# A change to a kernel

A Trainium2 kernel in Tile for eight cores. Each change is traced through the code before it is run; then its result is given, and at the end why.

## The inputs

From the reference program:

~~~python
D_MODEL = 1024
BATCH = 1
SEQ = 512
DEPTH = 1
MIX_WIDTH = D_MODEL
HEAD_DIM = 64
A_WIDTH = D_MODEL // 4
B_WIDTH = D_MODEL // 2
C_WIDTH = D_MODEL // 4
A_HEADS = A_WIDTH // HEAD_DIM
B_HEADS = B_WIDTH // HEAD_DIM
C_GROUPS = C_WIDTH // HEAD_DIM
IN_COLS = 2 * A_WIDTH + 3 * B_WIDTH + 2 * C_WIDTH
CHUNK = 128
MOBA_BLOCK = 256
MOBA_TOPK = 3
Q_BLK = 64
CONV_WIDTH = 31
MEM_LEN = 256
X_HEADS = 4
X_HEAD_DIM = D_MODEL // X_HEADS
D_FF = 4 * D_MODEL
EPS = 1e-6
kernel_name = "hymba_style_gmlp_moba_conformer_hybrid"
_drawn_inputs = setup_float32
def setup_float32(seed: int = 0) -> dict:
    key = jax.random.key(0)
    ks = jax.random.split(key, 24)
    f32 = jnp.float32
    L = DEPTH
    def nrm(k, shape, scale):
        return jax.random.normal(k, shape, f32) * scale
    def gain(k, shape):
        return 1.0 + 0.05 * jax.random.normal(k, shape, f32)
    return {
        "x": nrm(ks[0], (BATCH, SEQ, D_MODEL), 1.0),
        "mem": nrm(ks[1], (BATCH, MEM_LEN, D_MODEL), 1.0),
        "pre_mix_g": gain(ks[2], (L, D_MODEL)),
        "w_in": nrm(ks[3], (L, D_MODEL, IN_COLS), D_MODEL ** -0.5),
        "gate_ln_g": gain(ks[4], (L, A_WIDTH)),
        "gate_ln_b": nrm(ks[5], (L, A_WIDTH), 0.02),
        "w_s": nrm(ks[6], (L, A_HEADS, CHUNK, CHUNK), CHUNK ** -0.5),
        "b_s": nrm(ks[7], (L, A_HEADS, CHUNK), 0.02),
        "w_dw": nrm(ks[8], (L, CONV_WIDTH, C_WIDTH), CONV_WIDTH ** -0.5),
        "b_dw": nrm(ks[9], (L, C_WIDTH), 0.02),
        "conv_gn_g": gain(ks[10], (L, C_WIDTH)),
        "conv_gn_b": nrm(ks[11], (L, C_WIDTH), 0.02),
        "w_out": nrm(ks[12], (L, MIX_WIDTH, D_MODEL), MIX_WIDTH ** -0.5),
        "post_mix_g": gain(ks[13], (L, D_MODEL)),
        "pre_x_g": gain(ks[14], (L, D_MODEL)),
        "mem_g": gain(ks[15], (L, D_MODEL)),
        "w_xq": nrm(ks[16], (L, D_MODEL, D_MODEL), D_MODEL ** -0.5),
        "w_xkv": nrm(ks[17], (L, D_MODEL, 2 * D_MODEL), D_MODEL ** -0.5),
        "w_xo": nrm(ks[18], (L, D_MODEL, D_MODEL), D_MODEL ** -0.5),
        "post_x_g": gain(ks[19], (L, D_MODEL)),
        "pre_ffn_g": gain(ks[20], (L, D_MODEL)),
        "w_ff1": nrm(ks[21], (L, D_MODEL, D_FF), D_MODEL ** -0.5),
        "w_ff2": nrm(ks[22], (L, D_FF, D_MODEL), D_FF ** -0.5),
        "post_ffn_g": gain(ks[23], (L, D_MODEL)),
    }
def setup_float32(seed=0):
    import zlib
    import numpy as np
    out = dict(_drawn_inputs(seed))
    spreads = {}
    factors = {'gate_ln_g': 3.277, 'gate_ln_b': 6.839, 'b_s': 5.301, 'b_dw': 2.715, 'conv_gn_b': 5.599}
    for name, (base, spread) in spreads.items():
        noise = np.random.default_rng([zlib.crc32(name.encode()), seed]).standard_normal(out[name].shape)
        drawn = base * np.exp(spread * noise) if base else spread * noise
        out[name] = __import__('jax').numpy.asarray(drawn.astype(out[name].dtype))
    for name, factor in factors.items():
        out[name] = (out[name] * factor).astype(out[name].dtype)
    return out
def setup_inputs():
    return {k: jnp.asarray(v).astype(jnp.bfloat16) for k, v in setup_float32(0).items()}
~~~

## The kernel

This version passes the check below. Parts that the changes do not touch are left out, as marked.

~~~python
import numpy as np
import ml_dtypes
from concourse import bass, mybir
AXES = ("core_a", "core_b", "hbm")
G8 = [list(range(8))]
NEG = -1.0e30
EPS = 1e-6
def input_shard_spec():
    return {
        "w_ff1": (None, None, AXES),
        "w_ff2": (None, AXES, None),
    }
def _consts():
    bf = ml_dtypes.bfloat16
    i = np.arange(128)
    eye = np.eye(128)
    mask_q = np.where(i[None, :] <= i[:, None], 0.0, NEG)
    mask_k = np.where(i[:, None] <= i[None, :], 0.0, NEG)
    ones = np.ones((128, 128))
    mean = np.full((128, 128), 2.0 ** -10)
    blk64 = (i[:, None] // 64 == i[None, :] // 64) / 64.0
    blk8 = (i[:, None] // 8 == i[None, :] // 8) / 1024.0
    tril = (i[:, None] <= i[None, :]).astype(np.float64)
# ... lines 24 to 34 left out
    perm = np.zeros((8, 128, 128))
# ... lines 36 to 49 left out
def kernel(tc, ins, outs):
    nc = tc.nc
    bf = mybir.dt.bfloat16
    f32 = mybir.dt.float32
    AL = mybir.AluOpType
    AF = mybir.ActivationFunctionType
    ET = mybir.EngineType
    X = mybir.AxisListType.X
    V, S, T, P, Y = nc.vector, nc.scalar, nc.tensor, nc.gpsimd, nc.sync
# ... lines 59 to 68 left out
    def gate(later, earlier):
        tc.add_manual_dep(later.ins, earlier.ins.name,
                          mybir.DependencyInfo(mybir.DependencyClass.Sync, mybir.DependencyReason.DATA), reason="load order")
    with tc.sbuf_pool(name="sb", bufs=1) as sb, tc.sbuf_pool(name="wk", bufs=2) as wk, \
            tc.psum_pool(name="ps", bufs=1) as ps:
        def t(shape, dt, name):
            return sb.tile(shape, dt, name=name)
        def bank(name, shape=None):
            return ps.tile(shape or [128, 512], f32, tag="p", bufs=7, name=name)
        bsa = t([128, 8, 24], f32, "bsa")
# ... lines 79 to 82 left out
        oa = [t([128, 1024], bf, f"oa{c}") for c in range(4)]
        landing = [bsa, yall, kv, *x2a, *part, *oa]
        with tc.manual_schedule(engines={ET.PE, ET.Activation, ET.DVE, ET.SP, ET.Pool}), \
                tc.collective(replica_groups=G8, shared_outs=[b[:] for b in landing], sems=len(landing)) as cc:
            def exchange(dst, dst_ap, src_ap, **kw):
                j = next(n for n, b in enumerate(landing) if b is dst)
                inc = cc.remote_dma_broadcast_einops(dst_ap, src_ap, remote_sem=cc.sems[j], **kw)
                cc.wait_inc(cc.sems[j], inc, acquire=[dst[:]])
# ... lines 91 to 96 left out
            V.memset(warm[:], 0.0)
            V.memset(cvec[:], 0.0)
            V.memset(vecs[:], 0.0)
            S.dma_start(out=ca[:].rearrange("p a b -> p (a b)"), in_=c_ca[:, :])
            for i in (1, 3):
                S.dma_start(out=xt[i][:], in_=x_d[128 * i:128 * i + 128, :])
            S.preload_act_table_set("natural_log_exp_and_others")
            vec0 = t([8, 128], bf, "vec0")
            Y.dma_start(out=xt[0][:], in_=x_d[0:128, :])
# ... lines 106 to 121 left out
            cb = t([128, 8, 128], bf, "cb")
            mask_q, mask_k, mean_m, cen64, blk64, blk8, tril, sel = [cb[:, j, :] for j in range(8)]
            sele = t([128, 32], bf, "sele")
            Y.dma_start(out=cb[:].rearrange("p a b -> p (a b)"), in_=c_cb[:, :])
            for n, name in enumerate(["pre_mix_g", "post_mix_g", "pre_x_g", "mem_g", "post_x_g", "pre_ffn_g", "post_ffn_g"]):
                Y.dma_start(out=vecs[8 * n:8 * n + 8, :], in_=ins[name][0].rearrange("(k p) -> k p", p=128))
            qT = t([128, 512], bf, "qT")
            kT = t([128, 512], bf, "kT")
            Y.dma_start(out=qT[64:128, :], in_=c_qaug[:, :])
            Y.dma_start(out=kT[64:128, :], in_=c_kaug[ds(pid, 1), :, :].rearrange("a p t -> (a p) t"))
            xown = t([64, 1024], bf, "xown")
            Y.dma_start(out=xown[:], in_=x_d[ds(pid * 64, 64), :])
# ... lines 134 to 144 left out
            bs = t([128, 1], bf, "bs")
            P.dma_start(out=bs[:], in_=ins["b_s"][0][ds(qgrp, 1), :].rearrange("a t -> t a"))
            lng = t([128, 32], bf, "lng")
            lnb = t([128, 32], bf, "lnb")
            P.dma_start(out=lng[:], in_=ins["gate_ln_g"][0:1, ds(qid * 32, 32)].broadcast_to([128, 32]))
            P.dma_start(out=lnb[:], in_=ins["gate_ln_b"][0:1, ds(qid * 32, 32)].broadcast_to([128, 32]))
            wm = ps.tile([128, 512], f32, tag="w", bufs=1, name="wm")
            def heat(n):
                for _ in range(n):
                    T.matmul(wm[:], lhsT=warm[:, 0:128], rhs=warm[:], start=True, stop=True)
# ... lines 155 to 162 left out
            def x_stat(i):
                junk = wk.tile([128, 1024], bf, name="junk")
                acc = ss[i // 2][:, i % 2:i % 2 + 1]
                if i % 2 == 0:
                    V.scalar_tensor_tensor(junk[:], xt[i][:], 2.0 ** -10, xt[i][:], op0=AL.mult, op1=AL.mult, accum_out=acc)
                else:
                    S.activation(junk[:], xt[i][:], AF.Square, scale=1.0 / 32, accum_out=acc)
            def x_rstd(j):
                S.activation(ss[j][:], ss[j][:], AF.Ln, bias=EPS)
                S.activation(ss[j][:], ss[j][:], AF.Exp, scale=-0.5)
                for i in range(2):
                    V.tensor_scalar(dgr[2 * j + i][:], eye, ss[j][:, i:i + 1], None, op0=AL.mult)
            tr = {}
            def x_tr(i):
                pa, pb = bank("tr0"), bank("tr1")
                for k in range(8):
                    T.matmul((pa if k < 4 else pb)[:, 128 * (k % 4):128 * (k % 4) + 128], lhsT=xt[i][:, 128 * k:128 * k + 128],
                             rhs=dgr[i][:], start=(k % 4 == 0), stop=(k % 4 == 3), skip_group_check=True)
                tr[i] = pa, pb
            def x_out(i, h, by, ks=range(4)):
                c = slice(128 * i, 128 * i + 128)
                p = tr[i][h]
                if by is S:
                    for k in ks:
                        S.activation(hT[:, 4 * h + k, c], p[:, 128 * k:128 * k + 128], AF.Copy, scale=gmix[:, 4 * h + k:4 * h + k + 1])
                elif by is P:
                    S.activation(hT[:, 4 * h:4 * h + 4, c], p[:].rearrange("p (k t) -> p k t", k=4), AF.Copy)
                    P.tensor_tensor(hT[:, 4 * h:4 * h + 4, c], hT[:, 4 * h:4 * h + 4, c],
                                    gmix[:, 4 * h:4 * h + 4].unsqueeze(2).broadcast_to([128, 4, 128]), op=AL.mult)
                else:
                    lo, n = ks[0], len(ks)
                    by.tensor_tensor(hT[:, 4 * h + lo:4 * h + lo + n, c], p[:, 128 * lo:128 * (lo + n)].rearrange("p (k t) -> p k t", k=n),
                                     gmix[:, 4 * h + lo:4 * h + lo + n].unsqueeze(2).broadcast_to([128, n, 128]), op=AL.mult)
            va = bank("va")
            def va_mm(i):
                for k in range(8):
                    T.matmul(va[:, 128 * i:128 * i + 128], lhsT=hT[:, k, 128 * i:128 * i + 128], rhs=wva[:, k, :],
                             start=(i == 0 and k == 0), stop=(i == 3 and k == 7), skip_group_check=True)
            x_stat(0)
            x_stat(1)
            V.tensor_copy(gmix[:], gp0[:])
            x_rstd(0)
# ... lines 205 to 207 left out
            heat(1)
            x_tr(1)
            x_out(0, 1, P)
            x_out(0, 0, V)
            x_rstd(1)
            S.preload_act_table_set("gelu_and_others")
            heat(2)
            x_out(1, 0, V)
            x_tr(2)
            x_out(1, 1, P)
            x_out(2, 1, S)
            va_mm(0)
            x_tr(3)
            x_out(2, 0, V)
            x_out(3, 0, V)
            x_out(3, 1, V)
            va_mm(1)
            cps = bank("cps", [128, 32])
            T.matmul(cps[:, 0:32], lhsT=cvec[:], rhs=sele[:, 0:32], start=True, stop=True)
            va_mm(2)
            va_mm(3)
            va3 = va[:].rearrange("p (i c) -> p i c", i=4)
            vu = t([128, 4, 64], bf, "vu")
            S.activation(vu[:], va3[:, :, 64:128], AF.Gelu)
            vaug = t([128, 4, 128], bf, "vaug")
            P.memset(vaug[:], 1.0)
            bst = t([128, 4, 6], f32, "bst")
            for i in range(4):
                last_bn = V.bn_stats(bst[:, i, :], vu[:, i, 0:32])
            exchange(bsa, bsa[:], bst[:].rearrange("p a b -> p (a b)"), repeat="R p f -> S p R f")
            V.tensor_copy(vaug[:, :, 0:64], va3[:, :, 0:64])
            wkv = t([128, 8, 256], bf, "wkv")
# ... lines 240 to 248 left out
                rr = slice(4 * h, 4 * h + 4)
                for dst, src in ((wo[0:64, rr], wob[:, rr]), (wo[64:96, rr], woa[:, rr]), (wo[96:128, rr], woc[:, rr])):
                    Y.dma_start(out=dst, in_=src)
            wxq = t([128, 8, 1024], bf, "wxq")
            w_xq = ins["w_xq"][0].rearrange("(k p) c -> p k c", p=128)
            Y.dma_start(out=wxq[:, 0:3], in_=w_xq[:, 0:3])
            ag = bank("ag")
            for k in range(8):
                T.matmul(ag[:], lhsT=wag[:, k, :], rhs=hT[:, k, :], start=(k == 0), stop=(k == 7))
            wcol = t([128, 16], f32, "wcol")
            V.tensor_copy(wcol[:], cps[:, 0:16])
            wcb = t([128, 4], bf, "wcb")
            P.memset(wcb[:], 0.0)
            V.tensor_copy(wcb[0:64, 0:3], cps[0:64, 16:19])
            cw = t([128, 16, 64], bf, "cw")
            P.tensor_tensor(cw[:], perm[:, 0:64].unsqueeze(1).broadcast_to([128, 16, 64]),
                            wcol[:].unsqueeze(2).broadcast_to([128, 16, 64]), op=AL.mult)
            mss = t([128, 2], f32, "mss")
            mjunk = [wk.tile([128, 1024], bf, name="junk") for j in range(2)]
            V.scalar_tensor_tensor(mjunk[1][:], mem[:, 1, :], 2.0 ** -10, mem[:, 1, :], op0=AL.mult, op1=AL.mult, accum_out=mss[:, 1:2])
            S.activation(mjunk[0][:], mem[:, 0, :], AF.Square, scale=1.0 / 32, accum_out=mss[:, 0:1])
            th = t([64, 512], f32, "th")
            S.activation(th[:], ag[64:128, :], AF.Tanh, scale=0.5)
            S.preload_act_table_set("natural_log_exp_and_others")
            qp = [bank("qp", [128, 256]) for h in range(2)]
            for h in range(2):
                for k in range(8):
                    T.matmul(qp[h][:], lhsT=wqk[:, k, :], rhs=hT[:, k, 256 * h:256 * h + 256], start=(k == 0), stop=(k == 7))
            y2 = t([128, 544], bf, "y2")
            P.memset(y2[:], 0.0)
            V.scalar_tensor_tensor(y2[0:64, 32:544], th[:], 1.0, ag[0:64, :], op0=AL.add, op1=AL.mult)
            gps = bank("gps", [128, 64])
            T.matmul(gps[:], lhsT=vecs[:], rhs=eye[:, 0:64], start=True, stop=True)
            cps2 = bank("cps2", [128, 4])
            T.matmul(cps2[:, 0:4], lhsT=perm[:], rhs=wcb[:], start=True, stop=True)
            wps = bank("wps", [128, 128])
            T.matmul(wps[:], lhsT=ws[:], rhs=eye, start=True, stop=True)
            V.tensor_copy(kT[0:64, 0:256], qp[0][64:128, :])
            S.activation(qT[0:64, 0:256], qp[0][0:64, :], AF.Copy)
            V.tensor_copy(y2[64:128, 31:543], y2[0:64, 32:544])
            S.activation(qT[0:64, 256:512], qp[1][0:64, :], AF.Copy)
            V.tensor_copy(kT[0:64, 256:512], qp[1][64:128, :])
            gnc = t([128, 4], f32, "gnc")
            V.tensor_copy(gnc[:], cps2[:, 0:4])
            gc = t([128, 64], f32, "gc")
            S.activation(gc[:], gps[:], AF.Copy)
            g_pm, g_px, g_mem, g_pox, g_pf = [gc[:, 8 * n:8 * n + 8] for n in range(1, 6)]
            yT = t([128, 512], bf, "yT")
            att = {}
            def att_s(i):
                c = slice(128 * i, 128 * i + 128)
                n = 128 * (i + 1)
                sp = bank("sp")
                T.matmul(sp[:, 0:n], lhsT=qT[:, c], rhs=kT[:, 0:n], start=True, stop=False, skip_group_check=True)
                T.matmul(sp[:, c], lhsT=eye, rhs=mask_q, start=False, stop=True, skip_group_check=True)
                mx = wk.tile([128, 1], f32, name="mx")
                V.reduce_max(mx[:], sp[:, 0:n], axis=X)
                dg = wk.tile([128, 128], bf, name="dg")
                V.tensor_scalar(dg[:], eye, mx[:], -1.0, op0=AL.mult, op1=AL.mult)
                att[i] = dg
            def att_t(i):
                c = slice(128 * i, 128 * i + 128)
                n = 128 * (i + 1)
                dg = att[i]
                tp = bank("tp")
                for j in range(i + 1):
                    T.matmul(tp[:, 128 * j:128 * j + 128], lhsT=kT[:, 128 * j:128 * j + 128], rhs=qT[:, c], start=(j == 0), stop=False,
                             skip_group_check=True)
                T.matmul(tp[:, c], lhsT=eye, rhs=mask_k, start=False, stop=False, skip_group_check=True)
                T.matmul(tp[:, 0:n].rearrange("p (j q) -> p j q", q=128), lhsT=ones, rhs=dg[:].unsqueeze(1).broadcast_to([128, i + 1, 128]),
                         start=False, stop=True, skip_group_check=True)
                pT = wk.tile([128, 512], bf, name="pT")
                S.activation(pT[:, 0:n], tp[:, 0:n], AF.Exp, scale=0.125)
                att[i] = pT
            def att_v(i):
                pT = att[i]
                op = bank("op", [128, 128])
                for j in range(i + 1):
                    T.matmul(op[:], lhsT=vaug[:, j, :], rhs=pT[:, 128 * j:128 * j + 128], start=(j == 0), stop=(j == i))
                lr = wk.tile([64, 128], f32, name="lr")
                S.activation(lr[:], op[64:128, :], AF.Ln)
                S.activation(lr[:], lr[:], AF.Exp, scale=-1.0)
                att[i] = op, lr
            def att_o(i):
                c = slice(128 * i, 128 * i + 128)
                op, lr = att[i]
                return V.tensor_tensor(yT[0:64, c], op[0:64, :], lr[:], op=AL.mult)
            cv = bank("cv", [128, 256])
            def conv(lo, hi):
                for m in range(lo, hi):
                    for hf in range(2):
                        T.matmul(cv[64 * hf:64 * hf + 64, :], lhsT=cw[:, m, :], rhs=y2[:, 256 * hf + 2 * m + 2:256 * hf + 2 * m + 258],
                                 start=(m == 0), stop=(m == 15), tile_position=(0, 64 * hf))
            mT = t([128, 8, 256], bf, "mT")
            def mem_tr(j, hk, on_act):
                mp = bank("mp")
                for k in range(4):
                    T.matmul(mp[:, 128 * k:128 * k + 128], lhsT=mem[:, j, 512 * hk + 128 * k:512 * hk + 128 * k + 128], rhs=eye,
                             start=(k == 0), stop=(k == 3), skip_group_check=True)
                dst = mT[:, 4 * hk:4 * hk + 4, 128 * j:128 * j + 128]
                src = mp[:].rearrange("p (k t) -> p k t", k=4)
                if on_act:
                    S.activation(dst, src, AF.Copy)
                else:
                    V.tensor_copy(dst, src)
            def fold_mem(h):
                c = slice(128 * h, 128 * h + 128)
                P.tensor_tensor(wkv[:, :, c], wkv[:, :, c], g_mem.unsqueeze(2).broadcast_to([128, 8, 128]), op=AL.mult)
            att_s(0)
            att_s(1)
            mem_tr(0, 0, True)
            mem_tr(0, 1, True)
            fold_mem(0)
            conv(0, 4)
            att_s(2)
            att_t(0)
            conv(4, 8)
            att_t(1)
            att_s(3)
            mv = t([128, 4, 2], f32, "mv")
            bsa4 = bsa[:].rearrange("p r (i s) -> p i r s", i=4)
            bsr = t([128, 4, 48], f32, "bsr")
            V.tensor_copy(bsr[:].rearrange("p i (r s) -> p i r s", r=8), bsa4)
            for i in range(4):
                V.bn_aggr(mv[:, i, :], bsr[:, i, :])
            conv(8, 16)
            att_t(2)
            c1 = t([128, 256], bf, "c1")
            S.activation(c1[:], cv[:], AF.Identity, bias=gnc[:, 0:1])
            rsa = t([128, 4], f32, "rsa")
            S.activation(rsa[:], mv[:, :, 1], AF.Ln, bias=EPS)
            S.activation(rsa[:], rsa[:], AF.Exp, scale=-0.5)
            att_v(0)
            mu = bank("mu", [128, 256])
            T.matmul(mu[:], lhsT=cen64, rhs=c1[:], start=True, stop=True)
            sqc = t([128, 256], bf, "sqc")
            S.activation(sqc[:], mu[:], AF.Square)
            vl = t([128, 4, 32], f32, "vl")
            V.tensor_tensor(vl[:], vu[:, :, 0:32], mv[:, :, 0:1].broadcast_to([128, 4, 32]), op=AL.subtract)
            V.tensor_tensor(vl[:], vl[:], rsa[:].unsqueeze(2).broadcast_to([128, 4, 32]), op=AL.mult)
            vlb = t([128, 4, 32], bf, "vlb")
            P.tensor_tensor(vl[:], vl[:], lng[:].unsqueeze(1).broadcast_to([128, 4, 32]), op=AL.mult)
            P.tensor_tensor(vlb[:], vl[:], lnb[:].unsqueeze(1).broadcast_to([128, 4, 32]), op=AL.add)
            fold_mem(1)
            wsT = t([128, 128], bf, "wsT")
            V.tensor_tensor(wsT[:], wps[:], tril, op=AL.mult)
            att_t(3)
            att_v(1)
            vr = bank("vr", [128, 256])
            T.matmul(vr[:], lhsT=blk64, rhs=sqc[:], start=True, stop=True)
            att_o(0)
            att_o(1)
            rsc = t([128, 256], f32, "rsc")
            S.activation(rsc[:], vr[:], AF.Ln, bias=EPS)
            S.activation(rsc[:], rsc[:], AF.Exp, scale=-0.5)
            xc = t([128, 256], f32, "xc")
            V.tensor_tensor(xc[:], mu[:], rsc[:], op=AL.mult)
            V.tensor_scalar(xc[:], xc[:], gnc[:, 1:2], gnc[:, 2:3], op0=AL.mult, op1=AL.add)
            zc = t([128, 256], f32, "zc")
            V.tensor_scalar(zc[:], xc[:], -40.0, None, op0=AL.max)
            att_v(2)
            mxp = bank("mxp", [128, 128])
            T.matmul(mxp[:], lhsT=wsT[:], rhs=vlb[:].rearrange("p a b -> p (a b)"), start=True, stop=True)
            ya = t([128, 4, 32], bf, "ya")
            V.scalar_tensor_tensor(ya[:], mxp[:].rearrange("p (a b) -> p a b", a=4), bs[:], vu[:, :, 32:64], op0=AL.add, op1=AL.mult)
            S.activation(zc[:], zc[:], AF.Exp, scale=-1.0)
            S.activation(zc[:], zc[:], AF.Ln, bias=1.0)
            S.activation(zc[:], zc[:], AF.Exp, scale=-1.0)
            att_v(3)
            att_o(2)
            yap = bank("yap", [32, 512])
            for i in range(4):
                T.matmul(yap[:, 128 * i:128 * i + 128], lhsT=ya[:, i, :], rhs=eye, start=(i == 0), stop=(i == 3), skip_group_check=True)
            for hf in range(2):
                V.tensor_tensor(yT[96:128, 256 * hf:256 * hf + 256], xc[64 * hf:64 * hf + 32, :], zc[64 * hf:64 * hf + 32, :], op=AL.mult)
            S.activation(yT[64:96, :], yap[:], AF.Copy)
            last_y = att_o(3)
            exchange(yall, yall[:], yT[:], rearrange="R p (S t) -> S p R t")
            gate(Y.dma_start(out=wxq[:, 3:8], in_=w_xq[:, 3:8]), last_y)
            mem_tr(1, 0, False)
            mem_tr(1, 1, True)
            g1x = t([128, 8], f32, "g1x")
            V.tensor_tensor(g1x[:], g_pm, g_px, op=AL.mult)
            g2f = t([128, 8], f32, "g2f")
            V.tensor_tensor(g2f[:], g_pox, g_pf, op=AL.mult)
            def b8(col, n=64):
                return col.unsqueeze(2).broadcast_to([128, 8, n])
# ... lines 436 to 446 left out
            for j in range(2):
                V.tensor_scalar(dm[:, j, :], eye, mss[:, j:j + 1], None, op0=AL.mult)
            kvs = t([128, 512], bf, "kvs")
            rmb = t([128, 256], f32, "rmb")
            def keys():
                rmp = bank("rmp", [128, 256])
                T.matmul(rmp[:], lhsT=ones, rhs=dm[:].rearrange("p a b -> p (a b)"), start=True, stop=True)
                S.activation(rmb[:], rmp[:], AF.Copy)
                kp = bank("kp", [128, 256])
                for k in range(8):
                    T.matmul(kp[:], lhsT=wkv[:, k, 0:128], rhs=mT[:, k, :], start=(k == 0), stop=(k == 7))
                return kp
            def keys_out(kp):
                V.tensor_tensor(kvs[:, 0:256], kp[:], rmb[:], op=AL.mult)
            def values():
                vp = bank("vp", [128, 256])
                for j in range(2):
                    for k in range(8):
                        T.matmul(vp[:, 128 * j:128 * j + 128], lhsT=mT[:, k, 128 * j:128 * j + 128], rhs=wkv[:, k, 128:256],
                                 start=(j == 0 and k == 0), stop=(j == 1 and k == 7), skip_group_check=True)
                for j in range(2):
                    last = S.activation(kvs[:, 256 + 128 * j:384 + 128 * j], vp[:, 128 * j:128 * j + 128], AF.Copy, scale=mss[:, j:j + 1])
                return last
            def proj(w, rhs, name):
                yps = [bank(name, [128, 4, 64]) for h in range(2)]
                for h in range(2):
                    for r in range(8):
                        for m in range(4):
                            T.matmul(yps[h][:, m, :], lhsT=w[:, r, 512 * h + 128 * m:512 * h + 128 * m + 128], rhs=rhs[r // 4][:, r % 4, :],
                                     start=(r == 0 and m == 0), stop=(r == 7 and m == 3), skip_group_check=True)
                return yps
            def b4(col, h):
                return col[:, 4 * h:4 * h + 4].unsqueeze(2).broadcast_to([128, 4, 64])
            def post_norm(yps, gcomb, xgres, name, done, fill, gpost):
                sq = wk.tile([128, 8, 64], bf, name="sq")
                t1 = [wk.tile([128, 4, 64], bf, name=f"t1{h}") for h in range(2)]
                t2 = wk.tile([128, 8, 64], bf, name="t2")
                for h in range(2):
                    S.activation(sq[:, 4 * h:4 * h + 4], yps[h][:], AF.Square)
                    V.tensor_tensor(t1[h][:], yps[h][:], b4(gcomb, h), op=AL.mult)
                fill(0)
                V.tensor_tensor(t2[:, 0:4], yps[0][:], b4(gpost, 0), op=AL.mult)
                sp_ = bank("ssp", [128, 64])
                for k in range(8):
                    T.matmul(sp_[:], lhsT=mean_m, rhs=sq[:, k, :], start=(k == 0), stop=(k == 7))
                r = wk.tile([128, 64], f32, name="r")
                S.activation(r[:], sp_[:], AF.Ln, bias=EPS)
                rb = wk.tile([128, 64], bf, name="rb")
                S.activation(rb[:], r[:], AF.Exp, scale=-0.5)
                og = [t([128, 4, 64], bf, f"{name}{h}") for h in range(2)]
                for h in range(2):
                    V.tensor_tensor(t1[h][:], t1[h][:], rb[:].unsqueeze(1).broadcast_to([128, 4, 64]), op=AL.mult)
                    made = V.tensor_tensor(og[h][:], t1[h][:], xgres[:, 4 * h:4 * h + 4], op=AL.add)
                    done(og[h], h, made)
                fill(1)
                V.tensor_tensor(t2[:, 4:8], yps[1][:], b4(gpost, 1), op=AL.mult)
                return og, rb, t2
            def plain_norm(t2, rb, xres, name):
                oo = t([128, 8, 64], bf, name)
                V.tensor_tensor(t2[:], t2[:], rb[:].unsqueeze(1).broadcast_to([128, 8, 64]), op=AL.mult)
                V.tensor_tensor(oo[:], t2[:], xres, op=AL.add)
                return oo
            kp = keys()
            keys_out(kp)
            last_kv = values()
            heat(1)
            yp = proj(wo, (yall[:, 0:4], yall[:, 4:8]), "yp")
            x1g, rb1, t2x = post_norm(yp, g1x[:], xg, "x1g", lambda *_: None, lambda n: heat(1), g_pm)
            exchange(kv, kv[:], kvs[:], repeat="R p f -> S p R f")
            wxo = t([128, 8, 1024], bf, "wxo")
            w_xo = ins["w_xo"][0].rearrange("(k p) c -> p k c", p=128)
            for h in range(2):
                gate(Y.dma_start(out=wxo[:, 4 * h:4 * h + 4], in_=w_xo[:, 4 * h:4 * h + 4]), last_kv)
# ... lines 520 to 582 left out
            def send_x2(og, h, made):
                last_x2.append(made)
                exchange(x2a[h], x2a[h][:].rearrange("p r k t -> p r (k t)"), og[:].rearrange("p k t -> p (k t)"),
                         repeat="R p f -> S p R f")
# ... lines 587 to 602 left out
            for c in range(4):
                j2 = wk.tile([128, 128], bf, name="j2")
# ... lines 605 to 621 left out
            for m in range(4):
                rl = wk.tile([128, 512], bf, name="rl")
# ... lines 624 to 626 left out
            f2p, pcs, fins = {}, {}, {}
            def ff2(c, ms):
                if c not in f2p:
                    f2p[c] = [bank("f2p") for nh in range(2)]
                for m in ms:
                    for nh in range(2):
                        T.matmul(f2p[c][nh][:], lhsT=f1[:, m, 128 * c:128 * c + 128], rhs=wf2[:, m, 512 * nh:512 * nh + 512],
                                 start=(m == 0), stop=(m == 3))
            def ff2_out(c):
                pc = wk.tile([128, 1024], bf, name="pc")
                V.tensor_copy(pc[:, 0:512], f2p[c][0][:])
                S.activation(pc[:, 512:1024], f2p[c][1][:], AF.Copy)
                exchange(part[c], part[c][:], pc[:].rearrange("p (g e) -> p g e", g=8), rearrange="R (S t) g e -> S (t g) R e")
            def fin_sum(c):
                fs = bank("fs", [128, 128])
                for r in range(8):
                    T.matmul(fs[:], lhsT=eye, rhs=part[c][:, r, :], start=(r == 0), stop=(r == 7))
                j3 = wk.tile([128, 128], bf, name="j2")
                fss = wk.tile([128, 1], f32, name="fss")
                S.activation(j3[:], fs[:], AF.Square, accum_out=fss[:])
                fsb = wk.tile([128, 1], bf, name="fsb")
                V.tensor_copy(fsb[:], fss[:])
                fg = wk.tile([128, 128], f32, name="fg")
                V.tensor_tensor(fg[:], fs[:], g3[:], op=AL.mult)
                fins[c] = fsb, fg
            def fin(c):
                fsb, fg = fins[c]
                fm = bank("fm", [128, 2])
                T.matmul(fm[:, 0:1], lhsT=blk8, rhs=fsb[:], start=True, stop=True)
                fr = wk.tile([128, 1], f32, name="fr")
                S.activation(fr[:], fm[:, 0:1], AF.Ln, bias=e2[:, c:c + 1])
                S.activation(fr[:], fr[:], AF.Exp, scale=-0.5)
                fo = wk.tile([128, 128], bf, name="fo")
                V.scalar_tensor_tensor(fo[:], fg[:], fr[:], x2f[:, c, :], op0=AL.mult, op1=AL.add)
                exchange(oa[c], oa[c][:].rearrange("p (g e) -> p g e", g=8), fo[:],
                         repeat="R (t g) e -> S (R t) g e", sizes={"t": 16, "g": 8})
            def store(c):
                Y.dma_start(out=outs[0][0].rearrange("(r c t) d -> c r t d", r=8, c=4)[c], in_=oa[c][:])
            for c in range(2):
                ff2(c, range(4))
                ff2_out(c)
            for c in (2, 3):
                ff2(c, (0, 1))
                fin_sum(c - 2)
                ff2(c, (2,))
                fin(c - 2)
                ff2(c, (3,))
                ff2_out(c)
            store(0)
            fin_sum(2)
            fin(2)
            store(1)
            fin_sum(3)
            fin(3)
# ... lines 681 to 683 left out
~~~

## The check

Each version is built for the chip and then run in the instruction-level simulator with its race detector on. The run must end, and the outputs must be finite and agree with the reference within bounds. A version can fail by a data race, a semaphore race, a deadlock, NaN or inf, wrong values, a read of memory that it has not written, or a refusal by the build. The simulator fills memory that was never written with NaN and refuses most reads of bytes that still belong to an earlier tile. Tile gives a tile its slot at its first write; tiles of one tag take their slots in the order in which the code first writes them, while other ready work may be reordered; a deadlock over slots is found when the kernel is built.

## Change 1, to the kernel above

~~~diff
--- before.py
+++ after.py
@@ -97,6 +97,12 @@
             V.memset(warm[:], 0.0)
             V.memset(cvec[:], 0.0)
             V.memset(vecs[:], 0.0)
+            y2 = t([128, 544], bf, "y2")
+            V.memset(y2[:], 0.0)
+            vaug = t([128, 4, 128], bf, "vaug")
+            V.memset(vaug[:], 1.0)
+            wcb = t([128, 4], bf, "wcb")
+            V.memset(wcb[:], 0.0)
             S.dma_start(out=ca[:].rearrange("p a b -> p (a b)"), in_=c_ca[:, :])
             for i in (1, 3):
                 S.dma_start(out=xt[i][:], in_=x_d[128 * i:128 * i + 128, :])
@@ -123,8 +129,6 @@
             mask_q, mask_k, mean_m, cen64, blk64, blk8, tril, sel = [cb[:, j, :] for j in range(8)]
             sele = t([128, 32], bf, "sele")
             Y.dma_start(out=cb[:].rearrange("p a b -> p (a b)"), in_=c_cb[:, :])
-            for n, name in enumerate(["pre_mix_g", "post_mix_g", "pre_x_g", "mem_g", "post_x_g", "pre_ffn_g", "post_ffn_g"]):
-                Y.dma_start(out=vecs[8 * n:8 * n + 8, :], in_=ins[name][0].rearrange("(k p) -> k p", p=128))
             qT = t([128, 512], bf, "qT")
             kT = t([128, 512], bf, "kT")
             Y.dma_start(out=qT[64:128, :], in_=c_qaug[:, :])
@@ -147,6 +151,8 @@
             lng = t([128, 32], bf, "lng")
             lnb = t([128, 32], bf, "lnb")
             P.dma_start(out=lng[:], in_=ins["gate_ln_g"][0:1, ds(qid * 32, 32)].broadcast_to([128, 32]))
+            vecm = t([8, 128], bf, "vecm")
+            P.dma_start(out=vecm[:], in_=ins["mem_g"][0].rearrange("(k p) -> k p", p=128))
             P.dma_start(out=lnb[:], in_=ins["gate_ln_b"][0:1, ds(qid * 32, 32)].broadcast_to([128, 32]))
             wm = ps.tile([128, 512], f32, tag="w", bufs=1, name="wm")
             def heat(n):
@@ -198,6 +204,15 @@
                 for k in range(8):
                     T.matmul(va[:, 128 * i:128 * i + 128], lhsT=hT[:, k, 128 * i:128 * i + 128], rhs=wva[:, k, :],
                              start=(i == 0 and k == 0), stop=(i == 3 and k == 7), skip_group_check=True)
+            ag = [bank("ag", [128, 256]) for h in range(2)]
+            th = t([64, 2, 256], f32, "th")
+            def ag_mm(h):
+                for k in range(8):
+                    T.matmul(ag[h][:], lhsT=wag[:, k, :], rhs=hT[:, k, 256 * h:256 * h + 256], start=(k == 0), stop=(k == 7))
+            def gated(h):
+                c = 256 * h
+                V.scalar_tensor_tensor(y2[0:64, 32 + c:288 + c], th[:, h, :], 1.0, ag[h][0:64, :], op0=AL.add, op1=AL.mult)
+                V.tensor_copy(y2[64:128, 31 + c:287 + c], y2[0:64, 32 + c:288 + c])
             x_stat(0)
             x_stat(1)
             V.tensor_copy(gmix[:], gp0[:])
@@ -210,27 +225,36 @@
             x_out(0, 1, P)
             x_out(0, 0, V)
             x_rstd(1)
-            S.preload_act_table_set("gelu_and_others")
+            x_out(1, 1, P)
             heat(2)
             x_out(1, 0, V)
             x_tr(2)
-            x_out(1, 1, P)
             x_out(2, 1, S)
+            x_out(2, 0, V)
+            x_tr(3)
+            x_out(3, 0, V)
+            x_out(3, 1, V, range(0, 2))
+            x_out(3, 1, S, range(2, 4))
+            S.preload_act_table_set("gelu_and_others")
             va_mm(0)
-            x_tr(3)
-            x_out(2, 0, V)
-            x_out(3, 0, V)
-            x_out(3, 1, V)
-            va_mm(1)
             cps = bank("cps", [128, 32])
             T.matmul(cps[:, 0:32], lhsT=cvec[:], rhs=sele[:, 0:32], start=True, stop=True)
+            wcol = t([128, 16], f32, "wcol")
+            V.tensor_copy(wcol[:], cps[:, 0:16])
+            V.tensor_copy(wcb[0:64, 0:3], cps[0:64, 16:19])
+            cw = t([128, 16, 64], bf, "cw")
+            P.tensor_tensor(cw[:], perm[:, 0:64].unsqueeze(1).broadcast_to([128, 16, 64]),
+                            wcol[:].unsqueeze(2).broadcast_to([128, 16, 64]), op=AL.mult)
+            va_mm(1)
+            ag_mm(0)
             va_mm(2)
             va_mm(3)
             va3 = va[:].rearrange("p (i c) -> p i c", i=4)
+            S.activation(th[:, 0, :], ag[0][64:128, :], AF.Tanh, scale=0.5)
             vu = t([128, 4, 64], bf, "vu")
             S.activation(vu[:], va3[:, :, 64:128], AF.Gelu)
-            vaug = t([128, 4, 128], bf, "vaug")
-            P.memset(vaug[:], 1.0)
+            gated(0)
+            ag_mm(1)
             bst = t([128, 4, 6], f32, "bst")
             for i in range(4):
                 last_bn = V.bn_stats(bst[:, i, :], vu[:, i, 0:32])
@@ -249,50 +273,34 @@
                 rr = slice(4 * h, 4 * h + 4)
                 for dst, src in ((wo[0:64, rr], wob[:, rr]), (wo[64:96, rr], woa[:, rr]), (wo[96:128, rr], woc[:, rr])):
                     Y.dma_start(out=dst, in_=src)
+            for n, name in enumerate(["pre_mix_g", "post_mix_g", "pre_x_g", "mem_g", "post_x_g", "pre_ffn_g", "post_ffn_g"]):
+                Y.dma_start(out=vecs[8 * n:8 * n + 8, :], in_=ins[name][0].rearrange("(k p) -> k p", p=128))
             wxq = t([128, 8, 1024], bf, "wxq")
             w_xq = ins["w_xq"][0].rearrange("(k p) c -> p k c", p=128)
-            Y.dma_start(out=wxq[:, 0:3], in_=w_xq[:, 0:3])
-            ag = bank("ag")
-            for k in range(8):
-                T.matmul(ag[:], lhsT=wag[:, k, :], rhs=hT[:, k, :], start=(k == 0), stop=(k == 7))
-            wcol = t([128, 16], f32, "wcol")
-            V.tensor_copy(wcol[:], cps[:, 0:16])
-            wcb = t([128, 4], bf, "wcb")
-            P.memset(wcb[:], 0.0)
-            V.tensor_copy(wcb[0:64, 0:3], cps[0:64, 16:19])
-            cw = t([128, 16, 64], bf, "cw")
-            P.tensor_tensor(cw[:], perm[:, 0:64].unsqueeze(1).broadcast_to([128, 16, 64]),
-                            wcol[:].unsqueeze(2).broadcast_to([128, 16, 64]), op=AL.mult)
-            mss = t([128, 2], f32, "mss")
-            mjunk = [wk.tile([128, 1024], bf, name="junk") for j in range(2)]
-            V.scalar_tensor_tensor(mjunk[1][:], mem[:, 1, :], 2.0 ** -10, mem[:, 1, :], op0=AL.mult, op1=AL.mult, accum_out=mss[:, 1:2])
-            S.activation(mjunk[0][:], mem[:, 0, :], AF.Square, scale=1.0 / 32, accum_out=mss[:, 0:1])
-            th = t([64, 512], f32, "th")
-            S.activation(th[:], ag[64:128, :], AF.Tanh, scale=0.5)
+            Y.dma_start(out=wxq[:, 0:2], in_=w_xq[:, 0:2])
+            S.activation(th[:, 1, :], ag[1][64:128, :], AF.Tanh, scale=0.5)
             S.preload_act_table_set("natural_log_exp_and_others")
             qp = [bank("qp", [128, 256]) for h in range(2)]
             for h in range(2):
                 for k in range(8):
                     T.matmul(qp[h][:], lhsT=wqk[:, k, :], rhs=hT[:, k, 256 * h:256 * h + 256], start=(k == 0), stop=(k == 7))
-            y2 = t([128, 544], bf, "y2")
-            P.memset(y2[:], 0.0)
-            V.scalar_tensor_tensor(y2[0:64, 32:544], th[:], 1.0, ag[0:64, :], op0=AL.add, op1=AL.mult)
-            gps = bank("gps", [128, 64])
-            T.matmul(gps[:], lhsT=vecs[:], rhs=eye[:, 0:64], start=True, stop=True)
+            gated(1)
+            gps0 = bank("gps0", [128, 8])
+            T.matmul(gps0[:], lhsT=vecm[:], rhs=eye[0:8, 0:8], start=True, stop=True)
+            g_mem = t([128, 8], f32, "g_mem")
+            V.tensor_copy(g_mem[:], gps0[:])
             cps2 = bank("cps2", [128, 4])
             T.matmul(cps2[:, 0:4], lhsT=perm[:], rhs=wcb[:], start=True, stop=True)
             wps = bank("wps", [128, 128])
             T.matmul(wps[:], lhsT=ws[:], rhs=eye, start=True, stop=True)
             V.tensor_copy(kT[0:64, 0:256], qp[0][64:128, :])
             S.activation(qT[0:64, 0:256], qp[0][0:64, :], AF.Copy)
-            V.tensor_copy(y2[64:128, 31:543], y2[0:64, 32:544])
-            S.activation(qT[0:64, 256:512], qp[1][0:64, :], AF.Copy)
-            V.tensor_copy(kT[0:64, 256:512], qp[1][64:128, :])
             gnc = t([128, 4], f32, "gnc")
             V.tensor_copy(gnc[:], cps2[:, 0:4])
-            gc = t([128, 64], f32, "gc")
-            S.activation(gc[:], gps[:], AF.Copy)
-            g_pm, g_px, g_mem, g_pox, g_pf = [gc[:, 8 * n:8 * n + 8] for n in range(1, 6)]
+            wsT = t([128, 128], bf, "wsT")
+            V.tensor_tensor(wsT[:], wps[:], tril, op=AL.mult)
+            V.tensor_copy(kT[0:64, 256:512], qp[1][64:128, :])
+            S.activation(qT[0:64, 256:512], qp[1][0:64, :], AF.Copy)
             yT = t([128, 512], bf, "yT")
             att = {}
             def att_s(i):
@@ -301,9 +309,9 @@
                 sp = bank("sp")
                 T.matmul(sp[:, 0:n], lhsT=qT[:, c], rhs=kT[:, 0:n], start=True, stop=False, skip_group_check=True)
                 T.matmul(sp[:, c], lhsT=eye, rhs=mask_q, start=False, stop=True, skip_group_check=True)
-                mx = wk.tile([128, 1], f32, name="mx")
+                mx = t([128, 1], f32, f"mx{i}")
                 V.reduce_max(mx[:], sp[:, 0:n], axis=X)
-                dg = wk.tile([128, 128], bf, name="dg")
+                dg = t([128, 128], bf, f"dg{i}")
                 V.tensor_scalar(dg[:], eye, mx[:], -1.0, op0=AL.mult, op1=AL.mult)
                 att[i] = dg
             def att_t(i):
@@ -317,7 +325,7 @@
                 T.matmul(tp[:, c], lhsT=eye, rhs=mask_k, start=False, stop=False, skip_group_check=True)
                 T.matmul(tp[:, 0:n].rearrange("p (j q) -> p j q", q=128), lhsT=ones, rhs=dg[:].unsqueeze(1).broadcast_to([128, i + 1, 128]),
                          start=False, stop=True, skip_group_check=True)
-                pT = wk.tile([128, 512], bf, name="pT")
+                pT = t([128, 512], bf, f"pT{i}")
                 S.activation(pT[:, 0:n], tp[:, 0:n], AF.Exp, scale=0.125)
                 att[i] = pT
             def att_v(i):
@@ -325,7 +333,7 @@
                 op = bank("op", [128, 128])
                 for j in range(i + 1):
                     T.matmul(op[:], lhsT=vaug[:, j, :], rhs=pT[:, 128 * j:128 * j + 128], start=(j == 0), stop=(j == i))
-                lr = wk.tile([64, 128], f32, name="lr")
+                lr = t([64, 128], f32, f"lr{i}")
                 S.activation(lr[:], op[64:128, :], AF.Ln)
                 S.activation(lr[:], lr[:], AF.Exp, scale=-1.0)
                 att[i] = op, lr
@@ -353,59 +361,50 @@
                     V.tensor_copy(dst, src)
             def fold_mem(h):
                 c = slice(128 * h, 128 * h + 128)
-                P.tensor_tensor(wkv[:, :, c], wkv[:, :, c], g_mem.unsqueeze(2).broadcast_to([128, 8, 128]), op=AL.mult)
-            att_s(0)
-            att_s(1)
-            mem_tr(0, 0, True)
-            mem_tr(0, 1, True)
+                P.tensor_tensor(wkv[:, :, c], wkv[:, :, c], g_mem[:].unsqueeze(2).broadcast_to([128, 8, 128]), op=AL.mult)
             fold_mem(0)
-            conv(0, 4)
-            att_s(2)
+            conv(0, 8)
+            for i in range(4):
+                att_s(i)
+                if i == 1:
+                    mv = t([128, 4, 2], f32, "mv")
+                    bsa4 = bsa[:].rearrange("p r (i s) -> p i r s", i=4)
+                    bsr = t([128, 4, 48], f32, "bsr")
+                    V.tensor_copy(bsr[:].rearrange("p i (r s) -> p i r s", r=8), bsa4)
+                    for n in range(4):
+                        V.bn_aggr(mv[:, n, :], bsr[:, n, :])
+                    rsa = t([128, 4], f32, "rsa")
+                    S.activation(rsa[:], mv[:, :, 1], AF.Ln, bias=EPS)
+                    S.activation(rsa[:], rsa[:], AF.Exp, scale=-0.5)
+            conv(8, 16)
             att_t(0)
-            conv(4, 8)
             att_t(1)
-            att_s(3)
-            mv = t([128, 4, 2], f32, "mv")
-            bsa4 = bsa[:].rearrange("p r (i s) -> p i r s", i=4)
-            bsr = t([128, 4, 48], f32, "bsr")
-            V.tensor_copy(bsr[:].rearrange("p i (r s) -> p i r s", r=8), bsa4)
-            for i in range(4):
-                V.bn_aggr(mv[:, i, :], bsr[:, i, :])
-            conv(8, 16)
-            att_t(2)
             c1 = t([128, 256], bf, "c1")
             S.activation(c1[:], cv[:], AF.Identity, bias=gnc[:, 0:1])
-            rsa = t([128, 4], f32, "rsa")
-            S.activation(rsa[:], mv[:, :, 1], AF.Ln, bias=EPS)
-            S.activation(rsa[:], rsa[:], AF.Exp, scale=-0.5)
-            att_v(0)
-            mu = bank("mu", [128, 256])
-            T.matmul(mu[:], lhsT=cen64, rhs=c1[:], start=True, stop=True)
-            sqc = t([128, 256], bf, "sqc")
-            S.activation(sqc[:], mu[:], AF.Square)
             vl = t([128, 4, 32], f32, "vl")
             V.tensor_tensor(vl[:], vu[:, :, 0:32], mv[:, :, 0:1].broadcast_to([128, 4, 32]), op=AL.subtract)
             V.tensor_tensor(vl[:], vl[:], rsa[:].unsqueeze(2).broadcast_to([128, 4, 32]), op=AL.mult)
             vlb = t([128, 4, 32], bf, "vlb")
             P.tensor_tensor(vl[:], vl[:], lng[:].unsqueeze(1).broadcast_to([128, 4, 32]), op=AL.mult)
             P.tensor_tensor(vlb[:], vl[:], lnb[:].unsqueeze(1).broadcast_to([128, 4, 32]), op=AL.add)
+            att_t(2)
+            mu = bank("mu", [128, 256])
+            T.matmul(mu[:], lhsT=cen64, rhs=c1[:], start=True, stop=True)
+            sqc = t([128, 256], bf, "sqc")
+            S.activation(sqc[:], mu[:], AF.Square)
+            att_t(3)
             fold_mem(1)
-            wsT = t([128, 128], bf, "wsT")
-            V.tensor_tensor(wsT[:], wps[:], tril, op=AL.mult)
-            att_t(3)
-            att_v(1)
             vr = bank("vr", [128, 256])
             T.matmul(vr[:], lhsT=blk64, rhs=sqc[:], start=True, stop=True)
-            att_o(0)
-            att_o(1)
             rsc = t([128, 256], f32, "rsc")
             S.activation(rsc[:], vr[:], AF.Ln, bias=EPS)
             S.activation(rsc[:], rsc[:], AF.Exp, scale=-0.5)
             xc = t([128, 256], f32, "xc")
-            V.tensor_tensor(xc[:], mu[:], rsc[:], op=AL.mult)
-            V.tensor_scalar(xc[:], xc[:], gnc[:, 1:2], gnc[:, 2:3], op0=AL.mult, op1=AL.add)
+            V.scalar_tensor_tensor(xc[:], mu[:], gnc[:, 1:2], rsc[:], op0=AL.mult, op1=AL.mult)
             zc = t([128, 256], f32, "zc")
-            V.tensor_scalar(zc[:], xc[:], -40.0, None, op0=AL.max)
+            V.tensor_scalar(zc[:], xc[:], gnc[:, 2:3], -40.0, op0=AL.add, op1=AL.max)
+            att_v(0)
+            att_v(1)
             att_v(2)
             mxp = bank("mxp", [128, 128])
             T.matmul(mxp[:], lhsT=wsT[:], rhs=vlb[:].rearrange("p a b -> p (a b)"), start=True, stop=True)
@@ -414,19 +413,33 @@
             S.activation(zc[:], zc[:], AF.Exp, scale=-1.0)
             S.activation(zc[:], zc[:], AF.Ln, bias=1.0)
             S.activation(zc[:], zc[:], AF.Exp, scale=-1.0)
-            att_v(3)
+            att_o(0)
+            att_o(1)
             att_o(2)
             yap = bank("yap", [32, 512])
             for i in range(4):
                 T.matmul(yap[:, 128 * i:128 * i + 128], lhsT=ya[:, i, :], rhs=eye, start=(i == 0), stop=(i == 3), skip_group_check=True)
+            att_v(3)
             for hf in range(2):
-                V.tensor_tensor(yT[96:128, 256 * hf:256 * hf + 256], xc[64 * hf:64 * hf + 32, :], zc[64 * hf:64 * hf + 32, :], op=AL.mult)
+                V.scalar_tensor_tensor(yT[96:128, 256 * hf:256 * hf + 256], xc[64 * hf:64 * hf + 32, :], gnc[64 * hf:64 * hf + 32, 2:3],
+                                       zc[64 * hf:64 * hf + 32, :], op0=AL.add, op1=AL.mult)
             S.activation(yT[64:96, :], yap[:], AF.Copy)
+            mem_tr(0, 0, True)
             last_y = att_o(3)
             exchange(yall, yall[:], yT[:], rearrange="R p (S t) -> S p R t")
-            gate(Y.dma_start(out=wxq[:, 3:8], in_=w_xq[:, 3:8]), last_y)
-            mem_tr(1, 0, False)
-            mem_tr(1, 1, True)
+            gate(Y.dma_start(out=wxq[:, 2:8], in_=w_xq[:, 2:8]), last_y)
+            mem_tr(0, 1, False)
+            mem_tr(1, 0, True)
+            mem_tr(1, 1, False)
+            mss = t([128, 2], f32, "mss")
+            mjunk = [wk.tile([128, 1024], bf, name="junk") for j in range(2)]
+            V.scalar_tensor_tensor(mjunk[1][:], mem[:, 1, :], 2.0 ** -10, mem[:, 1, :], op0=AL.mult, op1=AL.mult, accum_out=mss[:, 1:2])
+            S.activation(mjunk[0][:], mem[:, 0, :], AF.Square, scale=1.0 / 32, accum_out=mss[:, 0:1])
+            gps = bank("gps", [128, 64])
+            T.matmul(gps[:], lhsT=vecs[:], rhs=eye[:, 0:64], start=True, stop=True)
+            gc = t([128, 64], f32, "gc")
+            V.tensor_copy(gc[:], gps[:])
+            g_pm, g_px, _, g_pox, g_pf = [gc[:, 8 * n:8 * n + 8] for n in range(1, 6)]
             g1x = t([128, 8], f32, "g1x")
             V.tensor_tensor(g1x[:], g_pm, g_px, op=AL.mult)
             g2f = t([128, 8], f32, "g2f")
@@ -448,25 +461,20 @@
                 V.tensor_scalar(dm[:, j, :], eye, mss[:, j:j + 1], None, op0=AL.mult)
             kvs = t([128, 512], bf, "kvs")
             rmb = t([128, 256], f32, "rmb")
-            def keys():
-                rmp = bank("rmp", [128, 256])
-                T.matmul(rmp[:], lhsT=ones, rhs=dm[:].rearrange("p a b -> p (a b)"), start=True, stop=True)
-                S.activation(rmb[:], rmp[:], AF.Copy)
-                kp = bank("kp", [128, 256])
-                for k in range(8):
-                    T.matmul(kp[:], lhsT=wkv[:, k, 0:128], rhs=mT[:, k, :], start=(k == 0), stop=(k == 7))
-                return kp
-            def keys_out(kp):
-                V.tensor_tensor(kvs[:, 0:256], kp[:], rmb[:], op=AL.mult)
+            kp = bank("kp", [128, 256])
+            for k in range(8):
+                T.matmul(kp[:], lhsT=wkv[:, k, 0:128], rhs=mT[:, k, :], start=(k == 0), stop=(k == 7))
+            rmp = bank("rmp", [128, 256])
+            T.matmul(rmp[:], lhsT=ones, rhs=dm[:].rearrange("p a b -> p (a b)"), start=True, stop=True)
+            S.activation(rmb[:], rmp[:], AF.Copy)
+            V.tensor_tensor(kvs[:, 0:256], kp[:], rmb[:], op=AL.mult)
             def values():
                 vp = bank("vp", [128, 256])
                 for j in range(2):
                     for k in range(8):
                         T.matmul(vp[:, 128 * j:128 * j + 128], lhsT=mT[:, k, 128 * j:128 * j + 128], rhs=wkv[:, k, 128:256],
                                  start=(j == 0 and k == 0), stop=(j == 1 and k == 7), skip_group_check=True)
-                for j in range(2):
-                    last = S.activation(kvs[:, 256 + 128 * j:384 + 128 * j], vp[:, 128 * j:128 * j + 128], AF.Copy, scale=mss[:, j:j + 1])
-                return last
+                return vp
             def proj(w, rhs, name):
                 yps = [bank(name, [128, 4, 64]) for h in range(2)]
                 for h in range(2):
@@ -506,12 +514,11 @@
                 V.tensor_tensor(t2[:], t2[:], rb[:].unsqueeze(1).broadcast_to([128, 8, 64]), op=AL.mult)
                 V.tensor_tensor(oo[:], t2[:], xres, op=AL.add)
                 return oo
-            kp = keys()
-            keys_out(kp)
-            last_kv = values()
-            heat(1)
             yp = proj(wo, (yall[:, 0:4], yall[:, 4:8]), "yp")
-            x1g, rb1, t2x = post_norm(yp, g1x[:], xg, "x1g", lambda *_: None, lambda n: heat(1), g_pm)
+            vps = []
+            x1g, rb1, t2x = post_norm(yp, g1x[:], xg, "x1g", lambda *_: None, lambda n: vps.append(values()) if n == 1 else heat(2), g_pm)
+            for j in range(2):
+                last_kv = S.activation(kvs[:, 256 + 128 * j:384 + 128 * j], vps[0][:, 128 * j:128 * j + 128], AF.Copy, scale=mss[:, j:j + 1])
             exchange(kv, kv[:], kvs[:], repeat="R p f -> S p R f")
             wxo = t([128, 8, 1024], bf, "wxo")
             w_xo = ins["w_xo"][0].rearrange("(k p) c -> p k c", p=128)
@@ -635,8 +642,9 @@
             def ff2_out(c):
                 pc = wk.tile([128, 1024], bf, name="pc")
                 V.tensor_copy(pc[:, 0:512], f2p[c][0][:])
-                S.activation(pc[:, 512:1024], f2p[c][1][:], AF.Copy)
+                last = S.activation(pc[:, 512:1024], f2p[c][1][:], AF.Copy)
                 exchange(part[c], part[c][:], pc[:].rearrange("p (g e) -> p g e", g=8), rearrange="R (S t) g e -> S (t g) R e")
+                return last
             def fin_sum(c):
                 fs = bank("fs", [128, 128])
                 for r in range(8):
@@ -661,18 +669,19 @@
                 exchange(oa[c], oa[c][:].rearrange("p (g e) -> p g e", g=8), fo[:],
                          repeat="R (t g) e -> S (R t) g e", sizes={"t": 16, "g": 8})
             def store(c):
-                Y.dma_start(out=outs[0][0].rearrange("(r c t) d -> c r t d", r=8, c=4)[c], in_=oa[c][:])
-            for c in range(2):
+                return Y.dma_start(out=outs[0][0].rearrange("(r c t) d -> c r t d", r=8, c=4)[c], in_=oa[c][:])
+            for c in range(3):
                 ff2(c, range(4))
                 ff2_out(c)
-            for c in (2, 3):
-                ff2(c, (0, 1))
-                fin_sum(c - 2)
-                ff2(c, (2,))
-                fin(c - 2)
-                ff2(c, (3,))
-                ff2_out(c)
-            store(0)
+            ff2(3, (0,))
+            fin_sum(0)
+            ff2(3, (1,))
+            fin(0)
+            ff2(3, (2, 3))
+            last_pc = ff2_out(3)
+            fin_sum(1)
+            fin(1)
+            gate(store(0), last_pc)
             fin_sum(2)
             fin(2)
             store(1)
~~~

### Trace

1. Hunks in order.
 - Hunk 1: `y2`, `vaug`, `wcb` are created early; their memsets move from Pool to DVE.
 - Hunk 2: the seven `vecs` loads leave the early SP queue.
 - Hunk 3: new `vecm` [8,128], loaded on the Pool queue.
 - Hunk 4: `ag` becomes two [128,256] banks; `th` is [64,2,256]; new `ag_mm` and `gated`.
 - Hunk 5: `x_out`/`va_mm` order; the last `x_out` is split over DVE and ACT; `wcol`, `wcb`, `cw` come earlier.
 - Hunk 6: `vecs` loads come after `wo`; `wxq[:, 0:2]`; new bank `gps0` and `g_mem`; `wsT` earlier.
 - Hunks 7-9: `mx`, `dg`, `pT`, `lr` move from `wk` tags to `sb` names.
 - Hunks 10-11: attention, conv and mem order; `xc`/`zc` algebra; `mss` and `gps` later.
 - Hunks 12-13: `kp` inline; `values()` inside `post_norm`.
 - Hunks 14-15: tail order; a gate on `store(0)`.

2. Do the early fills still precede the partial writes? `V.memset(y2[:], 0.0)` covers 544 columns. `gated(0)` writes rows 0:64, columns 32..287, then copies them to rows 64:128, columns 31..286. `gated(1)` writes 288..543 and 287..542. The union equals the old 32:544 and 31:543. Conv's last read is hf=1, m=15: 256+30+2=288 up to 544, inside the tile. `vaug` columns 64:128 stay 1.0, and `wcb` rows 64:128 stay 0. All are tracked tiles, so Tile orders these writes and reads.

3. `vecs` and `vecm`. The memset of `vecs` precedes its loads, and 7×8=56 rows are loaded before `T.matmul(gps[:], lhsT=vecs[:], ...)`. Rows 56:128 are zero. `gps0` takes K=8: `vecm` [8,128] against `eye[0:8, 0:8]` gives [128,8], whose column k is `mem_g` chunk k, equal to the old `gc[:, 24:32]`. `g_mem` is copied to SBUF by DVE, so the Pool `fold_mem` has no PSUM operand. The new unpacking uses `_` and cannot overwrite `g_mem`.

4. The split `x_out(3, 1, V, range(0, 2))` and `x_out(3, 1, S, range(2, 4))`: do DVE and ACT read one bank together? They do share `tr[3][1]` on all quadrants, and the Trainium skill's PSUM page says two different engines on one bank and quadrant collide, even with reads against reads. Both accesses go through one tile, though, and Tile serialises two engines' accesses to one bank within a tensor. DVE reads columns 0:256 into hT chunks 4,5; ACT reads 256:512 into chunks 6,7. The shape for n=2 is [128,2,128] on both sides. No overlap results.

5. Activation tables. `x_rstd(1)` runs Ln and Exp before `S.preload_act_table_set("gelu_and_others")`; then Tanh, Gelu, Tanh; then the log/exp set. The old order also ran Gelu and Tanh under the first set. The second preload precedes every later Ln and Exp. The `AF.Square` on `mem` now runs under the second set, as the squares of `post_norm` do.

6. Left-out loads: `wag` and `perm` are used earlier than before. Their loads lie in lines not printed, so nothing is guessed about them. If loaded before, the tile dependency orders the use.

7. Does the "p" tag with 7 slots run into a deadlock? Count tiles still needed at each first write, in code order.
 - At `x_tr(2)`: pairs 0 and 1 have all their `x_out` calls before it, so only the new pair is live.
 - At `va_mm(0)`: pair 3 is fully read in earlier code. Then `va` and `cps` make 2, and later `va` and `ag[0]` make 2. `gated(0)` precedes `ag_mm(1)`.
 - At `wps`: `ag[1]` already has its last read in `gated(1)`, and `va` ended at the `vaug` copy. Live: `qp` twice, `cps2`, `wps`, with `gps0` already read: 4.
 - Conv and scores: `cv` plus one `sp` at a time; at `att_t(0)` and `att_t(1)`, `cv` plus `tp`; at `att_t(3)`, `mu` plus `tp`.
 - `vr`: `mu`, `vr`. At `mxp`: `op` three times plus `mxp` = 4. At `yap`, `att_o(0..2)` are done. At op 3: `yap`, `op` = 2; `mem_tr(0,0)` adds `mp`.
 - `post_norm`: `yp` 1 and `ssp`, then `yp` 1 and `vp` when `values()` runs in `fill(1)`.
 - Tail: `f2p[3]` twice, `fs`, `fm` = at most 4.
 Every figure stays below 7, and the releasing reads come earlier in code order.

8. The `wk` to `sb` move. `att_s` now runs for i = 0..3 before any `att_t`. With two slots, `dg` of trip 2 would have needed `dg` of trip 0 freed by a later `att_t(0)`. The names `dg{i}` give four separate tiles, so trips 0, 1 and 3 never share. `mx`, `pT` and `lr` follow the same pattern. Growth is about 3.6 KiB per partition, small.

9. Loop variables: inside `for i in range(4)` the inner loop uses `n`, so `i` survives. `mv` and `rsa` are produced at i = 1, from `bsr`, copied from `bsa` after its `wait_inc(... acquire=[dst[:]])`. The `vl` lines come after. Other cores send `bsa` without needing anything from this stage, so DVE's wait ends.

10. Algebra. Old: xc = mu·rsc·g+b. New: xc = (mu·g)·rsc, zc = max(xc+b, −40), yT = (xc+b)·zc, where zc has become the sigmoid. Equal. For hf=1, `xc`, `gnc` and `zc` all start at partition 64, so the quadrant hang rule of the Trainium skill's vector page is not triggered. In the new `xc` line only `mu` lies in PSUM, within the one-PSUM-input limit.

11. Mem path. `mem_tr` covers (0,0), (0,1), (1,0), (1,1) before `kp`. `fold_mem(0)` precedes `kp` and `fold_mem(1)` precedes `values()`. `mss` is written before the left-out lines and `dm`. `kvs` columns 0:256 come from DVE and 256:512 from the two ACT copies, both before `exchange(kv, ...)`. `wxq` is loaded as 0:2 and 2:8, complete.

12. `values()` is called once, since `fill` sees n = 0 (heat) and n = 1. `vps[0]` therefore exists at the copies. Its bank remains until those reads, with no reuse ahead of them.

13. Tail. Can `store(0)` with its gate close a cycle? `last_pc` is the ACT copy of c=3, which depends on `ff2(3)` and on the `pc` slot of c=1, freed by an earlier send. It does not depend on any store. `pc` of c=2 likewise waits only for the send of c=0. `fin_sum(0)` reads `part[0]` after its acquire. `fins[0]` is consumed by `fin(0)` before `fin_sum(1)`. Each landing buffer has its own semaphore and one exchange, so order changes cannot mix increments.

14. Weighing. The riskiest new access is the ACT/DVE split read of `tr[3][1]`, closed by Tile's per-bank serialisation; next is the four-deep score phase, closed by `f"dg{i}"`. No fault follows from the printed lines; the remaining doubt is the unseen `wag` and `perm` loads. The forecast is that this version meets the check.

Verdict before the run: it passes the check (chance of passing: 88 in 100).

### Result

The version passed the check.

## Why change 1 passed

A near version deadlocked:

~~~text
concourse.bass_interp.DeadlockException: Deadlock detected!
Tile pT_517 (needed by I-518, InstActivation from kernel.py::327) is waiting for a slot of tag 'pT' (without tag= or offset=, a tile's tag is its name) of pool 'wk' (bufs=2); all of that tag's slots are held by pT_492, pT_499.
If the tiles on a line above must be live at the same time, raise bufs= for their tag or give some of them another tag.
Core 0, ins I-522, InstActivation from kernel.py::394 deadlocked waiting for instruction I-518, InstActivation from kernel.py::327 to start in instruction I-522
[cut]
~~~

From that version to this one:

~~~diff
--- before.py
+++ after.py
@@ -298,4 +298,6 @@
             gnc = t([128, 4], f32, "gnc")
             V.tensor_copy(gnc[:], cps2[:, 0:4])
+            wsT = t([128, 128], bf, "wsT")
+            V.tensor_tensor(wsT[:], wps[:], tril, op=AL.mult)
             V.tensor_copy(kT[0:64, 256:512], qp[1][64:128, :])
             S.activation(qT[0:64, 256:512], qp[1][0:64, :], AF.Copy)
@@ -308,7 +310,7 @@
                 T.matmul(sp[:, 0:n], lhsT=qT[:, c], rhs=kT[:, 0:n], start=True, stop=False, skip_group_check=True)
                 T.matmul(sp[:, c], lhsT=eye, rhs=mask_q, start=False, stop=True, skip_group_check=True)
-                mx = wk.tile([128, 1], f32, name="mx")
+                mx = t([128, 1], f32, f"mx{i}")
                 V.reduce_max(mx[:], sp[:, 0:n], axis=X)
-                dg = wk.tile([128, 128], bf, name="dg")
+                dg = t([128, 128], bf, f"dg{i}")
                 V.tensor_scalar(dg[:], eye, mx[:], -1.0, op0=AL.mult, op1=AL.mult)
                 att[i] = dg
@@ -324,5 +326,5 @@
                 T.matmul(tp[:, 0:n].rearrange("p (j q) -> p j q", q=128), lhsT=ones, rhs=dg[:].unsqueeze(1).broadcast_to([128, i + 1, 128]),
                          start=False, stop=True, skip_group_check=True)
-                pT = wk.tile([128, 512], bf, name="pT")
+                pT = t([128, 512], bf, f"pT{i}")
                 S.activation(pT[:, 0:n], tp[:, 0:n], AF.Exp, scale=0.125)
                 att[i] = pT
@@ -332,5 +334,5 @@
                 for j in range(i + 1):
                     T.matmul(op[:], lhsT=vaug[:, j, :], rhs=pT[:, 128 * j:128 * j + 128], start=(j == 0), stop=(j == i))
-                lr = wk.tile([64, 128], f32, name="lr")
+                lr = t([64, 128], f32, f"lr{i}")
                 S.activation(lr[:], op[64:128, :], AF.Ln)
                 S.activation(lr[:], lr[:], AF.Exp, scale=-1.0)
@@ -386,6 +388,4 @@
             P.tensor_tensor(vl[:], vl[:], lng[:].unsqueeze(1).broadcast_to([128, 4, 32]), op=AL.mult)
             P.tensor_tensor(vlb[:], vl[:], lnb[:].unsqueeze(1).broadcast_to([128, 4, 32]), op=AL.add)
-            wsT = t([128, 128], bf, "wsT")
-            V.tensor_tensor(wsT[:], wps[:], tril, op=AL.mult)
             att_t(2)
             mu = bank("mu", [128, 256])
~~~

The place most easily broken is the exponent tile `pT`. The change puts all four `att_t(i)` before `att_v(0)`, so four `pT` tiles are written before any is read. `pT = t([128, 512], bf, f"pT{i}")` gives each its own storage, so no exponent waits for a slot.

The near version kept `wk.tile(..., name="pT")` with `bufs=2`. The message says `pT_517`, needed by I-518 at the exponent in `att_t`, found both slots held by `pT_492` and `pT_499`, which are trips 0 and 1, since tiles of one tag are first written in code order. The slot of trip 0 is freed only by `att_v(0)`. Under `tc.manual_schedule` the tensor engine runs its list in code order, and `vr` stands before `att_v(0)`. `vr` reads `sqc`, whose Square comes on the scalar engine after the blocked exponent. I-522 at line 394, which is that Square by the line numbers of the diff, waits for I-518 to start, so the circle closes.

Deciding rule, from the message: tiles that must be live together need as many slots. The engine order comes from the code.

The kernel before change 1 also had two `pT` slots and ran `att_t(2)` before `att_v(0)`. It was protected because `att_v(0)` preceded `mu` and `att_v(1)` directly followed `att_t(3)`: neither needed later scalar work.

On a chip. No chip run of this version is shown, and a pass in the simulator leaves that open.

The trace in hindsight. The forecast was right. Step 8 reached the renaming that matters but argued it through `dg`. Its words "`mx`, `pT` and `lr` follow the same pattern" are false: `pT` of trip 0 is freed by `att_v(0)`, behind `vr`; `mx` by the next `V.tensor_scalar`; `lr` by `att_o(0)`.

Step 14's "closed by `f"dg{i}"`" names the wrong phase and line: the risk lay in the four exponents, and `f"pT{i}"` closes it. Two `dg` slots would only delay, since `att_t(0)` needs nothing that comes after the third `dg` write on DVE.

Step 7 counted only PSUM slots, and the circle lay in an SBUF tag. Step 6 rested on left-out lines for `wag` and `perm`; the pass settles that doubt for the simulator.

To carry over. When a reordering puts several producers of a two-slot tag ahead of their first consumer, follow the wait for the freed slot through each engine's code order and see whether the freeing instruction stands behind work that needs the blocked engine.
